# A change to a kernel

A Trainium2 kernel in raw Bass. Each change is traced through the code before it is run; then its result is given, and at the end why.

## The inputs

From the reference program:

~~~python
D_MODEL = 1024
BATCH = 1
SEQ = 256
DEPTH = 2
EPS = 1e-6
D_FF = 2816
CONV_WIDTH = 4
D_RG = D_MODEL // 2
RG_BLOCKS = 8
RG_C = 8.0
ML_HEADS = 4
D_ML = D_MODEL // 2
ML_HEAD_DIM = D_ML // ML_HEADS
ML_CHUNK = 128
D_AB_IN = 2 * D_RG + 4 * D_ML + 2 * ML_HEADS
NSA_HEADS = 16
NSA_GROUPS = 4
NSA_HEAD_DIM = 64
NSA_KV = NSA_GROUPS * NSA_HEAD_DIM
NSA_WIDTH = NSA_HEADS * NSA_HEAD_DIM
CMP_BLOCK = 32
CMP_STRIDE = 16
CMP_HIDDEN = 256
SEL_BLOCK = 64
SEL_TOPN = 8
WINDOW = 256
NSA_QBLOCK = 64
NSA_BRANCHES = 3
D_NSA_IN = NSA_WIDTH + 6 * NSA_KV + NSA_BRANCHES * NSA_HEADS
FORCED_SCORE = 1e6
N_EVEN = (DEPTH + 1) // 2
N_ODD = DEPTH // 2
DEPTH_2 = 1
CTX_LEN = 256
GRID_W = 64
POOL_WINDOWS = (2, 4, 8, 16)
POOL_WIDTH = D_MODEL // 2
POOL_GROUP = POOL_WIDTH // len(POOL_WINDOWS)
RET_HEADS = 4
RET_DK = 128
RET_DV = 256
RET_CHUNK = 128
ROPE_BASE = 10000.0
QK_WIDTH = RET_HEADS * RET_DK
V_WIDTH = RET_HEADS * RET_DV
OFF_POOL = 0
OFF_Q = OFF_POOL + POOL_WIDTH
def setup_inputs(seed=0):
    out = dict(first_inputs(seed))
    for name, value in second_inputs(seed + 1).items():
        if name != "x":
            out[name + "_2"] = value
    return out
def setup_inputs(seed=0):
    import zlib
    import numpy as np
    out = dict(_drawn_inputs(seed))
    spreads = {}
    factors = {'rg_b_r': 27.541,
     'rg_b_i': 8.0,
     'ml_conv_b': 5.144,
     'ml_b_i': 64.0,
     'nsa_pe_k': 8.0,
     'nsa_k_b1': 39.263,
     'nsa_v_b1': 7.943,
     'nsa_b_gate': 4.309,
     'norm_mix_g_2': 7.103,
     'norm_ffn_g_2': 36.376,
     'pool_scale_2': 3.134,
     'ret_norm_g_2': 24.036,
     'final_g_2': 7.757}
    for name, (base, spread) in spreads.items():
        noise = np.random.default_rng([zlib.crc32(name.encode()), seed]).standard_normal(out[name].shape)
        drawn = base * np.exp(spread * noise) if base else spread * noise
        out[name] = __import__('jax').numpy.asarray(drawn.astype(out[name].dtype))
    for name, factor in factors.items():
        out[name] = (out[name] * factor).astype(out[name].dtype)
    return out
~~~

## The kernel

This version passes the check below. Parts that the changes do not touch are left out, as marked.

~~~python
import concourse.bass as bass
from concourse import mybir
import numpy as np
# ... lines 4 to 9 stand in the diff
AX = mybir.AxisListType
P = 128
T = 256
TT = T // P
D = 1024
KD = D // P
# ... lines 16 to 19 left out
TILE = 2048
# ... lines 21 to 44 left out
VISITS = [(2, "c"), (3, "c"), (4, "cx")] + [(b, "x") for b in (1, 2, 3, 0)]
# ... lines 46 to 50 left out
        self.sem, self.base = sem, 0
    def at(self, n):
        return self.sem, n + self.base
# ... lines 54 to 56 left out
    def __call__(self, ins):
        self.counter.base += 1
        ins.then_inc(self.counter.sem, 1)
        self.eng.wait_ge(self.counter.sem, self.counter.base)
class Arena:
# ... lines 62 to 68 stand in the diff
        return t[:, :]
def sbuf_plan(nc):
    base = (nc.sbuf_base + 31) // 32 * 32
    end = nc.sbuf_usable_end // 32 * 32
    ring_end = base + (RAW + 2 * SPLIT) * TILE * 4
    keep = end - (3 * 8192 + 4256)
    return base, ring_end, keep, end
class Modulation:
    def __init__(self, kernel):
        self.k = kernel
        self.at = kernel.ring_end + 80384
        work = Arena(kernel.nc, "mod", self.at, kernel.ring_end + 80 * 1024)
# ... lines 81 to 83 left out
        work = Arena(kernel.nc, "modrows", kernel.ring_end + 36 * 1024, kernel.keep)
        self.rows = [work(f"row{i}", 512) for i in range(2)]
        self.ready, self.copied, self.turned, self.made = kernel.counters("mod_ready", "mod_row", "mod_turned", "mod_made")
    def keep(self, act, at):
        kept, (self.moved,) = at("condw", 14, 32 * KD + 2), self.k.counters("mod_moved")
# ... lines 89 to 110 left out
class Context:
    def __init__(self, kernel):
        self.k, nc = kernel, kernel.nc
        work = kernel.arena("context")
        self.hcT = tuple(work(f"hcT{n}", 2048, dt=F32R).rearrange("p (k t) -> p k t", k=KD) for n in ("high", "low"))
        work.at += 3 * 8192
        self.rows = work("in", TT * D).rearrange("p (t d) -> p t d", t=TT)
        work.at += 8192
        self.scaled_rows = work("scaled", TT * D).rearrange("p (t d) -> p t d", t=TT)
        self.bias = work("ada_b", 48)
        work.at = kernel.ring_end + 80 * 1024
# ... lines 122 to 127 left out
        (self.here, self.squared, self.var, self.scaled, self.turned, self.mods, self.modulated, self.high, self.low
         ) = kernel.counters("ctx_here", "ctx_squared", "ctx_var", "ctx_scaled", "ctx_turned", "ctx_mods", "ctx_modulated",
                             "ctx_high", "ctx_low")
        self.ss = kernel.stat[:, 0:TT]
    def sync(self, sp):
# ... lines 133 to 135 left out
        for dst, name in ((self.rope.rearrange("p s t n -> p (s t n)"), "rope"), (self.pscale, "pool_scale"),
                          (self.rnorm, "ret_norm"), (self.rcol.rearrange("p t s -> p (t s)"), "ret_col")):
            sp.dma_start(dst, self.k.dram[name]).then_inc(self.here.sem, 16)
        sp.dma_start(self.lg, self.k.dram["decay"].partition_broadcast(P).rearrange("p a d -> p (a d)")).then_inc(self.here.sem, 16)
    def scalar_rows(self, act):
        s_ = self.k.nc.scalar
# ... lines 142 to 146 left out
        s_.activation(self.ss, self.ss, ACT.Sqrt, scale=1.0 / D, bias=self.k.eps).then_inc(self.var.sem, 1)
        act.wait_ge(*self.var.at(2))
        s_.activation(self.scaled_rows[:, 1, :], self.rows[:, 1, :], ACT.Copy, scale=self.ss[:, 1:2]).then_inc(self.scaled.sem, 1)
    def vector_rows(self, dve):
        v_, k = self.k.nc.vector, self.k
        dve.wait_ge(*self.here.at(16 * 7))
        dve.wait_ge(*k.modulation.made.at(10))
        v_.tensor_tensor(k.modT[:, 0:40, :], k.modT[:, 0:40, :], self.bias[:, 0:40].unsqueeze(2).to_broadcast([P, 40, 2]), ALU.add
# ... lines 155 to 179 left out
    def vector_columns(self, dve):
        v_, g = self.k.nc.vector, self.k
# ... lines 182 to 186 left out
        def lows(b):
            dve.wait_ge(*self.high.at(2 * b + 2))
            for k in (2 * b, 2 * b + 1):
                v_.tensor_tensor(self.hcT[1][:, k, :], self.turned_part(k), self.hcT[0][:, k, :].bitcast(F32), ALU.subtract
                                 ).then_inc(self.low.sem, 1)
# ... lines 192 to 197 left out
class Kernel:
    def __init__(self, nc, dram, out):
# ... lines 200 to 202 left out
        rings = Arena(nc, "ring", self.base, self.ring_end)
        self.raw = rings("raw", RAW * TILE)
        self.high = rings("high", SPLIT * TILE, dt=F32R)
        self.low = rings("low", SPLIT * TILE, dt=F32R)
        keep = Arena(nc, "keep", self.keep, self.end)
        self.x = keep("x", KD * T).rearrange("p (k t) -> p k t", k=KD)
        self.xw = Arena(nc, "alias", keep.at, keep.at + 8192)("xT", KD * T).rearrange("p (k t) -> p k t", k=KD)
        self.spare_at = keep.at + 8192
        self.xT = tuple(keep(f"xT{n}", KD * T, dt=F32R).rearrange("p (k t) -> p k t", k=KD) for n in ("high", "low"))
# ... lines 212 to 226 left out
        self.retired, self.blocks, self.update, self.closing = [], ExitStack(), None, None
        self.block = self.blocks.enter_context(nc.Block())
        self.loaded = [self.counter(f"raw_loaded{s}") for s in range(RAW)]
        self.high_done, self.low_done, self.released = self.counters("high_made", "low_made", "tile_released")
        self.act_chain = self.counter("act_chain")
        self.dve_chain = self.counter("dve_chain")
        (self.kept,) = self.counters("x_kept")
        (self.product_done, self.added, self.xhigh, self.xlow, self.squared, self.reduced, self.summed, self.var,
         self.root) = self.counters("x_product", "x_added", "x_high", "x_low", "x_squared", "x_reduced", "x_summed",
# ... lines 236 to 265 left out
    def counters(self, *names):
        return [self.counter(n) for n in names]
    def arena(self, tag, whole=False):
        return Arena(self.nc, tag, self.base + RAW * TILE * 4 if whole else self.ring_end, self.keep)
    def raw_slot(self, n):
        at = (n - N_TILES + 4) % RAW * TILE
        return self.raw[:, at:at + TILE]
    def parts(self, n):
        at = (self.highs(n) - (N_TILES - len(WHOLE)) + 1) % SPLIT * TILE
        return self.high[:, at:at + TILE], self.low[:, at:at + TILE]
# ... lines 276 to 301 left out
    def make_lows(self, pool, used_end):
        end = min(used_end + SPLIT, self.first + self.tiles)
        def low(n, loop=0):
# ... lines 305 to 311 left out
            self.nc.gpsimd.tensor_tensor(low_, self.raw_slot(n), high.bitcast(F32), ALU.subtract
                                         ).then_inc(self.low_done.sem, 1)
        n = self.next_low
        while n < end:
            turns = (end - n) // RAW
            if turns >= 2 and not any(n <= i < n + turns * RAW for i in WHOLE):
                with pool.Fori(0, turns) as turn:
                    for s in range(RAW):
                        low(n + s, turn * RAW)
                n += turns * RAW
            else:
                low(n)
                n += 1
        self.next_low = end
    def make_low_quarter(self, pool, n, quarter):
        high, low = self.parts(n)
        cut = slice(quarter * TILE // 4, (quarter + 1) * TILE // 4)
# ... lines 329 to 331 left out
        ins = self.nc.gpsimd.tensor_tensor(low[:, cut], self.raw_slot(n)[:, cut], high[:, cut].bitcast(F32), ALU.subtract)
# ... lines 333 to 370 left out
        v_ = self.nc.vector
# ... lines 372 to 396 left out
    def low_dve(self, dve, b, gain):
        dve.wait_ge(*self.xhigh.at(2 * b + 2))
        for k in (2 * b, 2 * b + 1):
            self.nc.vector.scalar_tensor_tensor(self.xT[1][:, k, :], self.banked(b)[:, k % 2, :], gain[:, k:k + 1],
                                                self.xT[0][:, k, :].bitcast(F32), ALU.mult, ALU.subtract
# ... lines 402 to 412 left out
    def spread_act(self, act, gain, chunks=range(KD)):
        for k in chunks:
            act.wait_ge(*self.added.at(2 * (k // 2) + 2))
            self.nc.scalar.activation(self.xT[0][:, k, :], self.banked(k // 2)[:, k % 2, :], ACT.Copy, scale=gain[:, k:k + 1]
# ... lines 417 to 435 left out
    def root_act(self, act, bank):
        act.wait_ge(*self.summed.at(1))
        self.nc.scalar.activation(self.R, self.psum[bank][:, 0:T], ACT.Sqrt, scale=1.0 / D, bias=self.eps
# ... lines 439 to 448 left out
    def columns_dve(self, dve, bank, turned, made):
        dve.wait_ge(*turned.at(1))
        self.nc.vector.tensor_copy(self.rcol.unsqueeze(2),
# ... lines 452 to 469 left out
    def cols_product(self, pe, g0, tile, actT, kn, b0, ready=None, done=None, banks=None):
        done = done or self.product_done
        for i in range(kn // 2):
# ... lines 473 to 475 left out
            for j in range(KD):
                if banks and i == j % 2 == 0:
                    pe.wait_ge(*banks(j // 2))
                for kk in range(2):
                    at = kk * D + j * P
# ... lines 481 to 489 left out
        nc, ps = self.nc, self.psum
# ... lines 491 to 532 left out
        self.update = ("copy", 4, None)
    def ffn(self, g0, gain, beside=None, skip=0, early=None, fill=()):
        nc, ps = self.nc, self.psum
        v_, s_ = nc.vector, nc.scalar
# ... lines 537 to 555 left out
        bank = lambda i, up: ps[2 * (i % 2) + up]
# ... lines 557 to 574 left out
        def _(pe):
            def gate_up(i, second, loop):
# ... lines 577 to 580 left out
                high, low = self.parts(n)
# ... lines 582 to 597 left out
            def down(i, loop, start, stop):
                n = tile_d(i)
                self.need(pe, n, 3 * loop)
                high, low = self.parts(n)
# ... lines 602 to 697 left out
        def _(dve):
            if first:
                high, low = self.parts(g0)
# ... lines 701 to 714 left out
                for i in (1, 2):
                    high, low = self.parts(g0 + i)
# ... lines 717 to 731 left out
            def step(i, loop=0):
# ... lines 733 to 740 left out
                v_.tensor_tensor(h[1], pair(i, 1), h[0].bitcast(F32), ALU.subtract).then_inc(hlow.sem, 1)
# ... lines 742 to 757 left out
        self.update, self.closing = ("half", 4, None), tile_d(N - 1)
# ... lines 759 to 818 left out
        self.cols = work("cols", 16).rearrange("p (n c) -> p n c", c=4)
# ... lines 820 to 827 left out
    def load_constants(self, sp):
        for dst, name in ((self.taps.rearrange("p m k -> p (m k)"), "ab_taps"), (self.cols.rearrange("p n c -> p (n c)"), "ab_cols"),
                          (self.wif.rearrange("p k f -> p (k f)"), "ab_if"), (self.bif, "ab_b"), (self.bound, "ab_mask"),
                          (self.sel, "ab_sel"), (self.modulation.cond.rearrange("p k s -> p (k s)"), "cond"), (self.modulation.pick, "ada_pick")):
            sp.dma_start(dst, self.dram[name]).then_inc(self.small.sem, 16)
    def prepare_scalar(self, act):
        s_, y = self.nc.scalar, self.lam_work[0]
# ... lines 835 to 839 left out
    def prepare_vector(self, dve):
        v_, link = self.nc.vector, Chain(dve, self.dve_chain)
# ... lines 842 to 846 left out
        v_.scalar_tensor_tensor(y, s1, -1.0, mx, ALU.mult, ALU.subtract).then_inc(self.lam1.sem, 1)
        dve.wait_ge(*self.wsplit.at(1))
        v_.tensor_tensor(self.wif_parts[1], self.wif, self.wif_parts[0].bitcast(F32), ALU.subtract).then_inc(self.wsplit.sem, 1)
# ... lines 850 to 853 left out
    def ab(self):
        nc, ps, G = self.nc, self.psum, G_AB
        v_, s_ = nc.vector, nc.scalar
        self.begin_stage()
        taps, cols, bif, bound, sel, mod = self.taps, self.cols, self.bif, self.bound, self.sel, self.modulation
# ... lines 859 to 866 left out
        work.at = self.constants_end
# ... lines 868 to 884 left out
        def over(name, at, n, parts=P, dt=F32):
# ... lines 886 to 909 left out
        bank = lambda n: ps[BANK[n]]
# ... lines 911 to 941 left out
        def _(pool):
# ... lines 943 to 949 left out
            g_.tensor_tensor(xc_parts[1], xc, xc_parts[0].bitcast(F32), ALU.subtract).then_inc(xcl.sem, 1)
# ... lines 951 to 1088 left out
        def _(act):
            def tap(n):
                act.wait_ge(*freed.at(n + 1))
                src = xa[:, n, 0:T] if n < 4 else qk[:, n - 4, 0:T]
                s_.activation(bank(n)[:, 0:T], src, ACT.Identity, scale=taps[:, n, 0:1], bias=taps[:, n, 4:5]).then_inc(tapped.sem, 1)
# ... lines 1094 to 1146 left out
            for c in range(4):
                s_.activation(a[:, c, :], r[:, c, :], ACT.Exp, scale=negc[:, c:c + 1])
                s_.activation(uP[c], r[:, c, :], ACT.Tanh, scale=posc[:, c:c + 1]).then_inc(decays.sem, 1)
            act.wait_ge(*turned.at(1))
            s_.activation(aCol, ps[5][:, 0:8], ACT.Copy)
            s_.activation(em, ps[5][:, 8:16], ACT.Exp, scale=-1.0).then_inc(colsr.sem, 1)
# ... lines 1153 to 1172 left out
            for t in range(TT):
                act.wait_ge(*done.at(17 + t))
                s_.activation(v1[:, t, :, 0:128], bank(16 + t)[:, :].rearrange("p (h d) -> p h d", h=4), ACT.Copy,
                              scale=self.rcol[:, t:t + 1]).then_inc(vmade.sem, 1)
# ... lines 1177 to 1190 left out
            s_.activation(rt, ssP, ACT.Sqrt, scale=1.0 / ML_DH, bias=self.eps).then_inc(n2.sem, 1)
            mod_made(act, 5)
            high(14)
            for t in (1, 0):
                act.wait_ge(*done.at(20))
                s_.activation(bank(18 + t)[:, :], bank(18 + t)[:, :], ACT.Sigmoid, scale=self.rcol[:, t:t + 1]).then_inc(omade.sem, 1)
            high(15)
            act.wait_ge(*turn2.at(1))
            for c in range(4):
                s_.activation(yB[0][:, 4 + c, :], ps[c // 2][:, (c % 2) * T:(c % 2 + 1) * T], ACT.Copy,
                              scale=cols[:, 3, c:c + 1]).then_inc(yhigh.sem, 1)
# ... lines 1202 to 1205 left out
        def _(dve):
# ... lines 1207 to 1213 left out
            def evict(n):
                dve.wait_ge(*done.at(n + 1))
                dst = xa[:, n, 3:] if n < 4 else qk[:, n - 4, 3:] if n < 12 else ga[:, n - 12, :]
                v_.tensor_tensor(dst, bank(n)[:, 0:T], self.R, ALU.mult).then_inc(freed.sem, 1)
            def convolve(n):
                dve.wait_ge(*tapped.at(n + 1))
                src, dst = (xa[:, n, :], xc[:, n, :]) if n < 4 else (qk[:, n - 4, :], qc[:, n - 4, :])
# ... lines 1221 to 1241 left out
            v_.scalar_tensor_tensor(ex, mn, 2.0, fr, ALU.mult, ALU.subtract).then_inc(r1.sem, 1)
# ... lines 1243 to 1301 left out
            v_.tensor_tensor(yA[1], r, yA[0].bitcast(F32), ALU.subtract).then_inc(ydone.sem, 1)
# ... lines 1303 to 1319 left out
        self.update, self.closing = ("one", 4, None), G + AB_OUT[3]
# ... lines 1321 to 1328 left out
    def load_nsa_constants(self, sp):
        w2, pe_, b1, gw, gb, causal, cm, blocks, small = self.nsa_small
        for dst, name in ((pe_, "nsa_pe"), (gw.rearrange("p k n -> p (k n)"), "nsa_gw"),
# ... lines 1332 to 1334 left out
            sp.dma_start(dst, self.dram[name]).then_inc(small.sem, 16)
        sp.dma_start(gb, self.dram["nsa_gb"].partition_broadcast(P).rearrange("p a d -> p (a d)")).then_inc(small.sem, 16)
    def nsa(self):
        nc, ps, G = self.nc, self.psum, G_NSA
        v_, s_ = nc.vector, nc.scalar
# ... lines 1340 to 1346 left out
        work.at = self.nsa_small_end
# ... lines 1348 to 1382 left out
        bank = lambda n: ps[BANK[n]]
        before = lambda n: max([m for m in range(n) if BANK[m] == BANK[n]], default=-1)
# ... lines 1385 to 1419 left out
        def _(pe):
# ... lines 1421 to 1530 left out
            def values(n):
# ... lines 1532 to 1541 left out
                for t in range(TT):
                    for b in range(2):
                        col = br * 256 + (2 * (c // 4) + b) * 64
# ... lines 1545 to 1557 left out
        def _(act):
# ... lines 1559 to 1592 left out
            s_.activation(s2, s2, ACT.Exp, scale=SC).then_inc(cexp.sem, 1)
# ... lines 1594 to 1613 left out
            for t in range(TT):
                act.wait_ge(*vdone.at(t + 1))
                s_.activation(vv[:, t, :], ps[1 + t][:, :], ACT.Copy, scale=self.rcol[:, t:t + 1]).then_inc(vready.sem, 1)
# ... lines 1617 to 1636 left out
        def _(dve):
# ... lines 1638 to 1640 left out
            v_.tensor_tensor(gw_parts[1], gw, gw_parts[0].bitcast(F32), ALU.subtract).then_inc(gsplit.sem, 1)
# ... lines 1642 to 1673 left out
            for a in range(2):
                both = hid[1][:, :, 2 * a:2 * a + 2, :].rearrange("p c b n -> p c (b n)")
                v_.tensor_copy(hidR[:, a], both.unsqueeze(2).to_broadcast([P, 2, 4, 32])).then_inc(repl.sem, 1)
# ... lines 1677 to 1689 left out
            v_.tensor_tensor(flat, flat, mx.unsqueeze(2).to_broadcast([P, 32, 16]), ALU.subtract).then_inc(mxs.sem, 1)
# ... lines 1691 to 1701 left out
            v_.tensor_tensor(flat, flat, co.unsqueeze(2).to_broadcast([P, 32, 16]), ALU.mult).then_inc(csum.sem, 1)
# ... lines 1703 to 1705 left out
            for a in range(2):
                v_.tensor_tensor(Vbd[:, a, :, :], R[:, a, :].unsqueeze(1).to_broadcast([P, 8, 64]),
                                 blocks.unsqueeze(2).to_broadcast([P, 8, 64]), ALU.mult).then_inc(vbd.sem, 1)
# ... lines 1709 to 1716 left out
            def o_low(j):
                dve.wait_ge(*ohigh.at(2 * j + 2))
                for k in (2 * j, 2 * j + 1):
                    v_.tensor_tensor(self.xT[1][:, k, :], ps[j][:, (k % 2) * T:(k % 2 + 1) * T],
                                     self.xT[0][:, k, :].bitcast(F32), ALU.subtract).then_inc(olow.sem, 1)
# ... lines 1722 to 1744 left out
        self.update, self.closing = ("one", 4, None), G + 17
    def softplus_tail(self, link, y, mx, s1, s2, q_):
        v_ = self.nc.vector
# ... lines 1748 to 1762 left out
    def second(self):
        nc, ps, G = self.nc, self.psum, G_SECOND
        v_, s_ = nc.vector, nc.scalar
# ... lines 1766 to 1768 left out
        def at(name, kb, cols, dt=F32):
            return Arena(nc, f"mix2_{name}", self.ring_end + 1024 * kb - 64 * (kb >= 16), self.keep)(name, cols, dt=dt)
# ... lines 1771 to 1794 left out
        S = at("S", 72, 2048).rearrange("p (s h e) -> p s h e", s=2, h=4)
# ... lines 1796 to 1798 left out
        units = [(v, b, who) for v, (b, whose) in enumerate(VISITS) for who in whose]
# ... lines 1800 to 1804 left out
        both, shaped, lgy, lge, lgr = self.counters("s2_root_both", "s2_shaped", "s2_lgy", "s2_lge", "s2_lg")
        cw, kw, cs, cse, qkt, qke = self.counters("cx_w", "cx_kw", "cx_S", "cx_S_out", "rt_qk_turned", "rt_qkT")
        roped, dpre, dexp, dec, qdm = self.counters("rt_roped", "rt_D_arg", "rt_D", "rt_dec", "rt_qd")
        sc_, pt_, y_, ye, yvar, yroot, yn, tn, rsc, rhigh, rlow = self.counters(
            "rt_scores", "rt_P", "rt_y", "rt_y_out", "rt_var", "rt_root", "rt_yn", "rt_turned", "rt_gated", "rt_high", "rt_low")
        pd, pde, pm, phigh, plow, pout, pmul = self.counters("pl_d", "pl_dT", "pl_m", "pl_high", "pl_low", "pl_out", "pl_gated")
        gate, gfree, rout, merged, mhigh, mlow = self.counters("mg_gate", "mg_gate_out", "mg_ret", "mg_sum", "mg_high", "mg_low")
# ... lines 1812 to 1826 left out
        def _(pe):
            def unit(n):
                v, b, who = units[n]
                if n == 0:
                    pe.wait_ge(*c.low.at(4))
                if n >= 2:
                    pe.wait_ge(*freed.at(2 * n - 2))
                self.moving_cols(pe, [ps[(2 * n + t) % 4][:, :] for t in range(TT)], G, 2 * v, hcT if who == "c" else self.xT,
                                 done, n + 1 == NU or units[n + 1][0] != v, {0: c.low, FIRST_X: self.xlow}.get(n))
            def column(n):
                tile = gate_tile(n)
                if n < 4:
                    pe.wait_ge(*freed.at(2 * NU - 3 + n))
                else:
                    pe.wait_ge(*gfree.at(n - 3))
                w = self.ring_tile(pe, G, tile)
                self.stationary_cols(ps[n % 4][:, 0:T], w, n % 2, self.xT).then_inc(gate.sem, 1)
                if n % 2:
                    self.give_back(tile)
# ... lines 1846 to 1890 left out
            column(0)
            column(1)
            scores(0)
            scores(1)
            column(2)
            column(3)
            retained(0)
            scores(2)
            column(4)
            column(5)
            retained(1)
            scores(3)
            for h in (2, 3):
                column(4 + h)
                retained(h)
            column(8)
# ... lines 1907 to 1914 left out
            column(9)
            column(10)
            column(11)
# ... lines 1918 to 1924 left out
            column(12)
# ... lines 1926 to 1935 left out
            column(13)
            column(14)
            column(15)
            pe.wait_ge(*rlow.at(KD))
            self.cols_product(pe, G, POOL_OUT, mT, 4, 4, done=pout)
            for n in range(16, 24):
                column(n)
# ... lines 1943 to 1946 left out
        def _(act):
# ... lines 1948 to 1950 left out
            def evict(n):
                v, b, who = units[n]
                for t in range(TT):
# ... lines 1954 to 1959 left out
                    elif b == 2:
                        ins = s_.activation(kc[:, t, :] if who == "c" else qkn[:, t, 512:], src, ACT.Copy, scale=KS)
# ... lines 1962 to 1964 left out
            def column(n):
                act.wait_ge(*gate.at(n + 1))
                s_.activation((gnT, gpT, grT)[n // 8][:, n % 8, :], ps[n % 4][:, 0:T], ACT.Silu if n < 8 else ACT.Sigmoid
                              ).then_inc(gfree.sem, 1)
# ... lines 1969 to 1973 left out
            for k in range(KD):
                ins = s_.activation(sq2[:, k, :], self.x[:, k, :], ACT.Square, scale=self.gains[:, 8, k:k + 1])
# ... lines 1976 to 1981 left out
            s_.activation(R2, R2, ACT.Sqrt, scale=1.0 / D, bias=self.eps).then_inc(self.var.sem, 1)
# ... lines 1983 to 1993 left out
            for s in range(2):
                for h in range(4):
                    s_.activation(wfb[:, s, h, :], rcol[:, :, s], ACT.Exp, scale=lg[:, 4 * s + h:4 * s + h + 1]).then_inc(cw.sem, 1)
# ... lines 1997 to 1999 left out
            for s in range(2):
                for h in range(4):
                    s_.activation(qd[:, s, h, :], rows_[:, s, :], ACT.Exp, scale=lg[:, 4 * s + h:4 * s + h + 1]).then_inc(dec.sem, 1)
# ... lines 2003 to 2028 left out
            for h, tile in enumerate((17, 18)):
                column(2 * h)
                column(2 * h + 1)
                high(tile)
            retained(0)
            column(4)
            column(5)
            high(19)
            retained(1)
            column(6)
            retained(2)
            column(7)
            high(21)
            retained(3)
            column(8)
# ... lines 2044 to 2049 left out
            column(9)
            high(22)
            column(10)
            column(11)
            high(23)
            act.wait_ge(*pm.at(1))
            for g in range(4):
                s_.activation(mT[0][:, g, :], ps[6 + g // 2][:, (g % 2) * T:(g % 2 + 1) * T], ACT.Copy, scale=pscale[:, g:g + 1]
                              ).then_inc(phigh.sem, 1)
            column(12)
# ... lines 2060 to 2065 left out
            column(13)
            high(24)
            retained_high(2)
            column(14)
            retained_high(3)
            column(15)
            high(25, 26, 27)
            for n in range(16, 24):
                column(n)
# ... lines 2075 to 2083 left out
        def _(dve):
# ... lines 2085 to 2097 left out
            def low(k):
                dve.wait_ge(*self.xhigh.at(k + 1))
                v_.scalar_tensor_tensor(self.xT[1][:, k, :], sq[:, k, :], self.modT[:, k, 0:1], self.xT[0][:, k, :].bitcast(F32),
                                        ALU.add, ALU.subtract).then_inc(self.xlow.sem, 1)
            for k in range(KD):
                v_.scalar_tensor_tensor(sq[:, k, :], self.x[:, k, :], self.gA[:, 3, k:k + 1], R2, ALU.mult, ALU.mult
                                        ).then_inc(shaped.sem, 1)
                if k:
                    low(k - 1)
            low(KD - 1)
# ... lines 2108 to 2110 left out
            v_.scalar_tensor_tensor(y, s1, -1.0, mx, ALU.mult, ALU.subtract).then_inc(lgy.sem, 1)
# ... lines 2112 to 2123 left out
            for t in range(TT):
                cos, sin = (rope[:, s, t, :].unsqueeze(1).to_broadcast([P, 8, 64]) for s in range(2))
# ... lines 2126 to 2130 left out
                v_.tensor_tensor(lo, ra, rb, ALU.subtract)
# ... lines 2132 to 2171 left out
            for t in range(TT):
                for h in range(4):
                    n = 4 * t + h
                    last = v_.tensor_scalar(yv[:, t, h, :], yv[:, t, h, :], mv[:, n, 0:1], mv[:, n, 1:2], ALU.subtract, ALU.mult)
            last.then_inc(yn.sem, 1)
            for g in range(4):
                dve.wait_ge(*phigh.at(2 * (g // 2) + 2))
                v_.scalar_tensor_tensor(mT[1][:, g, :], ps[6 + g // 2][:, (g % 2) * T:(g % 2 + 1) * T], pscale[:, g:g + 1],
                                        mT[0][:, g, :].bitcast(F32), ALU.mult, ALU.subtract).then_inc(plow.sem, 1)
            dve.wait_ge(*gfree.at(8))
            def retained_low(b):
                dve.wait_ge(*rhigh.at(2 * b + 2))
                for k in (2 * b, 2 * b + 1):
                    v_.tensor_tensor(rT[1][:, k, :], ps[4 + b][:, (k % 2) * T:(k % 2 + 1) * T], rT[0][:, k, :].bitcast(F32),
                                     ALU.subtract).then_inc(rlow.sem, 1)
# ... lines 2187 to 2199 left out
            def merged_low(b):
                dve.wait_ge(*mhigh.at(b + 1))
                v_.tensor_tensor(two(mgT[1], b), ps[b][:, :], two(mgT[0], b).bitcast(F32), ALU.subtract).then_inc(mlow.sem, 2)
# ... lines 2203 to 2217 left out
        self.update, self.closing = ("gate", 4, self.modT[:, 16:24, 0]), G + OUT + 3
    def peer(self):
        nc, ps, G, mod = self.nc, self.psum, G_PEER, self.modulation
        v_, s_, g_ = nc.vector, nc.scalar, nc.gpsimd
        self.begin_stage()
        N = PEER_KEYS
        N0, EXP_AT, TURN_AT, GATE_AT = 38, 32, 36, 104
        QUADS = T // 4
        a_at = self.keep - N * T * 4
        side = Arena(nc, "peerS", self.base, self.base + 4 * TILE * 4)
# ... lines 2228 to 2238 stand in the diff
        third = [third(f"GA3{n}", T, dt=F32R) for n in ("high", "low")]
        cell = lambda part, n: third[part] if n == N - 1 else GA[part][:, n % 2, :]
        A = Arena(nc, "peerA", a_at, self.keep)("A", N * T).rearrange("p (n t) -> p n t", t=T)
        last_tile = Arena(nc, "peerL", a_at, self.keep)("last", 2 * D, dt=F32R).rearrange("p (s n) -> p s n", s=2)
        halves_of = lambda m, part: last_tile[:, part, :] if m == 2 * N - 1 else (high, low)[part][:, m % 2, :]
        at = lambda name, kb, cols: Arena(nc, f"peerT_{name}", self.ring_end + 1024 * kb - 64 * (kb >= 16), self.keep)(name, cols)
        keys = at("keys", 0, TILE)
# ... lines 2246 to 2250 left out
        rank = Arena(nc, "peerR", self.ring_end + 32 * 1024, self.keep)
# ... lines 2252 to 2265 left out
        done, freed, here, sdone, sfree, xhigh, xlow = self.counters("pr_done", "pr_freed", "pr_here", "pr_scores", "pr_sfreed",
                                                                    "pr_xhigh", "pr_xlow")
        stored, here_iota, here_final, gate_made = self.counters("out_written", "pr_iota", "pr_final_g", "pr_gate_made")
        tk1, tk2, tk3, tk4, tk5, shifted = self.counters("tk_sub", "tk_exp", "tk_ready", "tk_turned", "tk_T", "tk_shifted")
        loaded = self.counters("ex_loaded0", "ex_loaded1", "ex_loaded2")
# ... lines 2271 to 2276 stand in the diff
            "out_inverse", "out_gained", "out_high_half", "out_low_half", "ex_last_low")
        xt = self.x.rearrange("p k t -> p (k t)").rearrange("p (t h d) -> p t h d", t=TT, h=2)
        x_rows = self.x.rearrange("p k t -> p (k t)").rearrange("p (t d) -> p t d", t=TT)
# ... lines 2280 to 2287 stand in the diff
        def weighted(n):
            return min(max(4 * (n - N0), 0), T)
        @self.block.sync
        def _(sp):
# ... lines 2292 to 2297 left out
            for m in range(2 * N):
                if m >= 3:
                    sp.wait_ge(*made_low.at(2 * (m - 3) + 2))
                half = slice(0, D) if m < N else slice(D, 2 * D)
# ... lines 2302 to 2305 left out
                if m == N + 16:
                    sp.wait_ge(*gc.at(2))
                    sp.dma_start(final, self.dram["final_g"].partition_broadcast(P).rearrange("p a d -> p (a d)")
# ... lines 2309 to 2315 left out
        def _(pool):
            self.make_lows(pool, N_TILES)
            for m, h in ((m, h) for m in range(2 * N) for h in range(2)):
                if m < 2 * N - 1:
                    cut = slice(h * 512, (h + 1) * 512)
                    pool.wait_ge(*made_high.at(2 * m + h + 1))
                    g_.tensor_tensor(low[:, m % 2, cut], xraw[:, m % 3, cut], high[:, m % 2, cut].bitcast(F32),
                                     ALU.subtract).then_inc(made_low.sem, 1)
            pool.wait_ge(*here_final.at(16))
            for t in range(TT):
                pool.wait_ge(*tailed.at(2 * t + 1))
                g_.tensor_tensor(xt[:, t, 0, :], xt[:, t, 0, :], final[:, 0:512], ALU.mult).then_inc(finaled.sem, 1)
        @self.block.tensor
        def _(pe):
# ... lines 2330 to 2339 left out
            def up(n):
                if n >= 2:
                    pe.wait_ge(*gelued.at(n - 1))
                    if weighted(n - 2):
                        pe.wait_ge(*upmult.at(n - 2 - N0))
                for h in range(2):
                    pe.wait_ge(*made_low.at(2 * n + h + 1))
                    for k in range(4 * h, 4 * h + 4):
                        last = self.product(ps[n % 2][:, 0:T], [u[:, n % 2, k * P:(k + 1) * P] for u in (high, low)],
                                            [x[:, k, :] for x in self.xT], k == 0, k == KD - 1)
                    last.then_inc(used.sem, 1)
            def quad(q):
                pe.wait_ge(*wrows.at(q + 1))
# ... lines 2353 to 2362 stand in the diff
                pe.wait_ge(*gal.at(n + 1))
                for h in range(2):
                    pe.wait_ge(*made_low.at(2 * m + h + 1))
                    for t in range(TT):
                        last = self.product(ps[4 + 2 * t + h][:, :], [g[:, n % 2, t * P:(t + 1) * P] for g in GA],
                                            [v[:, m % 2, h * 512:(h + 1) * 512] for v in (high, low)], n == 0, n == N - 1)
# ... lines 2369 to 2400 left out
            for n in range(N):
# ... lines 2402 to 2410 left out
                if N0 <= n < N0 + QUADS:
                    if n == N0:
                        pe.wait_ge(*tk5.at(3))
                    quad(n - N0)
                if n == GATE_AT:
                    pe.wait_ge(*wcopied.at(QUADS))
                    pe.wait_ge(*wmult.at(QUADS))
# ... lines 2418 to 2440 left out
        def _(act):
# ... lines 2442 to 2461 left out
                    ins = s_.activation(ps[n % 2][:, 0:w], ps[n % 2][:, 0:w], ACT.Gelu)
                if w < T:
                    ins = s_.activation(A[:, n, w:], ps[n % 2][:, w:T], ACT.Gelu)
                ins.then_inc(gelued.sem, 1)
            def copy_weights(q):
# ... lines 2467 to 2474 stand in the diff
                if 2 <= n < N - 1:
                    act.wait_ge(*used.at(2 * N + 2 * (n - 2) + 2))
                if weighted(n):
                    act.wait_ge(*upmult.at(n - N0))
# ... lines 2479 to 2506 left out
                    for h in range(2):
                        split(1, h)
            scores_out(3)
            split(2, 0)
# ... lines 2511 to 2518 stand in the diff
                if n == GATE_AT:
                    act.wait_ge(*gr.at(1))
                    for b in range(2):
                        s_.activation(g2[:, b * 512:(b + 1) * 512], ps[2 + b][:, :], ACT.Copy).then_inc(gc.sem, 1)
                if n == N - 3:
                    act.wait_ge(*wmult.at(QUADS))
# ... lines 2525 to 2536 left out
            def square(i):
                t, cut = PIECES[i]
                act.wait_ge(*weighed.at(i + 1))
                s_.activation(spill[:, cut], x_rows[:, t, cut], ACT.Square, scale=1.0 / 32,
# ... lines 2541 to 2553 left out
            for t in range(TT):
                act.wait_ge(*finaled.at(t + 1))
                act.wait_ge(*inverted.at(t + 1))
                s_.activation(xt[:, t, 0, :], xt[:, t, 0, :], ACT.Copy, scale=rstd[:, t:t + 1]).then_inc(ended_act.sem, 1)
        @self.block.vector
        def _(dve):
            link = Chain(dve, self.dve_chain)
            def top16(rows, src, spare, values, index):
# ... lines 2562 to 2570 left out
                for r in rows:
                    last = v_.max(values[:, r, 8:16], spare[:, r - n0, :])
                link(last)
                for r in rows:
                    last = v_.max_index(index[:, r, 8:16], values[:, r, 8:16], spare[:, r - n0, :])
# ... lines 2576 to 2588 stand in the diff
                dve.wait_ge(*wcopied.at(w // 4))
                v_.tensor_tensor(A[:, n, 0:w], ps[n % 2][:, 0:w], A[:, n, 0:w], ALU.mult).then_inc(upmult.sem, 1)
            def weigh_stored(q):
                n = N0 + q + 1
# ... lines 2593 to 2600 stand in the diff
            def x_low(k):
                dve.wait_ge(*xhigh.at(k + 1))
                v_.scalar_tensor_tensor(self.xT[1][:, k, :], xs[:, k, :], self.modT[:, 24 + k, 0:1],
                                        self.xT[0][:, k, :].bitcast(F32), ALU.add, ALU.subtract).then_inc(xlow.sem, 1)
            for k in range(KD):
# ... lines 2606 to 2613 left out
            jot = jot_.unsqueeze(1).unsqueeze(1).to_broadcast([P, 4, 16, 16])
            jot_there = jot_bank.unsqueeze(1).unsqueeze(1).to_broadcast([P, 4, 16, 16])
            pairs = val.rearrange("p (r s) k -> p r s k", s=2)
            ids = idf.rearrange("p (r s) k -> p r s k", s=2)
            for b in range(4):
# ... lines 2619 to 2621 left out
                link(v_.tensor_tensor(cand.rearrange("p r (i j) -> p r i j", i=16),
                                      pairs[:, r, 0, :].unsqueeze(3).to_broadcast([P, 4, 16, 16]),
                                      pairs[:, r, 1, :].unsqueeze(2).to_broadcast([P, 4, 16, 16]), ALU.add))
                top16(range(4 * b, 4 * b + 4), cand, cspare, best, pos)
                if b == 3:
                    for t in range(TT):
                        sums = best.rearrange("p (b t h) k -> p t b h k", b=4, t=TT)[:, t]
                        v_.tensor_tensor(weight[:, 8 * t:8 * t + 8].rearrange("p (b h) k -> p b h k", b=4), sums,
                                         sums[:, :, :, 0:1].to_broadcast([P, 4, 2, 16]), ALU.subtract).then_inc(tk1.sem, 1)
# ... lines 2631 to 2639 left out
                for part, (which, out) in enumerate(((hi, i1), (lo, i2))):
                    link(v_.tensor_tensor(eq, which[:, r].unsqueeze(3).to_broadcast([P, 4, 16, 16]), jot_there if b else jot,
                                          ALU.is_equal))
                    link(v_.tensor_tensor(eq, eq, ids[:, r, part, :].unsqueeze(2).to_broadcast([P, 4, 16, 16]), ALU.mult))
                    link(v_.tensor_reduce(out.rearrange("p (t b h) k -> p t b (h k)", t=TT, b=4)[:, :, b],
                                          eq.rearrange("p (t h) k j -> p t (h k) j", t=TT), AX.X, ALU.add))
            dve.wait_ge(*tk2.at(1))
            link(v_.tensor_reduce(sm, weight, AX.X, ALU.add))
            link(v_.reciprocal(sm, sm))
# ... lines 2649 to 2656 stand in the diff
                unit_rows(q)
            def split_low(n):
                dve.wait_ge(*gah.at(n + 1))
                v_.tensor_tensor(cell(1, n), A[:, n, :], cell(0, n).bitcast(F32), ALU.subtract).then_inc(gal.sem, 1)
            for n in range(N0, N):
# ... lines 2662 to 2666 left out
                q = n - N0
                if q < QUADS:
                    weigh_stored(q)
                    if q + 4 < QUADS:
# ... lines 2671 to 2676 left out
            for n in range(2, N):
                split_low(n)
                if n == N // 2:
                    dve.wait_ge(*gc.at(2))
                    dve.wait_ge(*here_final.at(16))
                    link(v_.tensor_copy(gain_bank, final[:, 512:]))
            for h in range(2):
                m, cut = 2 * N - 1, slice(h * 512, (h + 1) * 512)
                dve.wait_ge(*made_high.at(2 * m + h + 1))
                v_.tensor_tensor(halves_of(m, 1)[:, cut], xraw[:, m % 3, cut], halves_of(m, 0)[:, cut].bitcast(F32), ALU.subtract
# ... lines 2687 to 2741 left out
def rows_tiles(w):
    r = w.shape[0] // 256
    return [w[256 * i:256 * (i + 1)].reshape(2, P, D).transpose(1, 0, 2).reshape(P, TILE) for i in range(r)]
def tiles_of(block):
    return [block[:, i:i + TILE] for i in range(0, block.shape[1], TILE)]
# ... lines 2747 to 2752 left out
        both = np.concatenate([w_gu[:, 256 * i:256 * (i + 1)], w_gu[:, D_FF + 256 * i:D_FF + 256 * (i + 1)]], 1)
# ... lines 2754 to 2757 left out
def rg_tile(w_r, w_i):
# ... lines 2759 to 2763 left out
    return out.reshape(P, TILE)
# ... lines 2765 to 2771 left out
def layout(x, ffn1_norm, ffn1_w_gu, ffn1_w_down, mix_norm, ffn2_norm, ffn2_w_gu, ffn2_w_down, ab_w_in,
# ... lines 2773 to 2812 left out
    pw = np.zeros((P, TILE), np.float32)
# ... lines 2814 to 2817 left out
    s_tiles.append(peer_keys_2[0].transpose(3, 0, 1, 2).reshape(P, TILE))
# ... lines 2819 to 2822 left out
    v = peer_v_2[0].reshape(P, P, D)
    experts = np.concatenate([u.transpose(1, 3, 2, 0).reshape(P, P, D), v.transpose(1, 0, 2)], 2)
# ... lines 2825 to 2856 left out
    row, col = np.repeat(np.arange(rows, dtype=np.float32), 64), np.tile(np.arange(64, dtype=np.float32), rows)
    inv = np.float32(10000.0) ** (-np.arange(32, dtype=np.float32) / 32)
    ang = np.concatenate([row[:, None] * inv, col[:, None] * inv], 1).astype(np.float32)
# ... lines 2860 to 2883 left out
OUT_SHAPE = (1, T, D)
# ... lines 2885 to 2898 left out
~~~

## The check

Each version is built for the chip and then run in the instruction-level simulator with its race detector on. The run must end, and the outputs must be finite and agree with the reference within bounds. A version can fail by a data race, a semaphore race, a deadlock, NaN or inf, wrong values, a read of memory that it has not written, or a refusal by the build. The simulator fills memory that was never written with NaN and refuses most reads of bytes that still belong to an earlier tile.

## Change 1, to the kernel above

~~~diff
--- before.py
+++ after.py
@@ -4,6 +4,7 @@
 from contextlib import ExitStack
 F32 = mybir.dt.float32
 F32R = mybir.dt.float32r
+F16 = mybir.dt.float16
 U32 = mybir.dt.uint32
 ALU = mybir.AluOpType
 ACT = mybir.ActivationFunctionType
@@ -62,7 +63,7 @@
     def __init__(self, nc, tag, start, end):
         self.nc, self.tag, self.at, self.end = nc, tag, start, end
     def __call__(self, name, cols, parts=P, dt=F32):
-        size = (cols * 4 + 31) // 32 * 32
+        size = (cols * (2 if dt == F16 else 4) + 31) // 32 * 32
         t = self.nc.alloc_sbuf_tensor_at(f"{self.tag}_{name}", [parts, cols], dt, offset=self.at)
         self.at += size
         assert self.at <= self.end, (self.tag, name, self.at, self.end)
@@ -2228,11 +2229,12 @@
         high = side("high", 2 * D, dt=F32R).rearrange("p (s n) -> p s n", s=2)
         low = side("low", 2 * D, dt=F32R).rearrange("p (s n) -> p s n", s=2)
         g2 = Arena(nc, "peerG2", side.at, a_at)("g2", D)
-        O1 = side("O1", 16 * P).rearrange("p (q n) -> p q n", q=16)
-        O2 = side("O2", 16 * P).rearrange("p (q n) -> p q n", q=16)
+        units_at = side.at
+        O1, O2 = side("O1", 16 * P), side("O2", 16 * P)
         side = Arena(nc, "peerS2", side.at, a_at)
         xraw = side("raw", 3 * D).rearrange("p (s n) -> p s n", s=3)
         GT, I1T, I2T = (side(n, T) for n in ("GT", "I1T", "I2T"))
+        SCALE, LOW_ACT = 2.0 ** 14, 3
         GA = [side(f"GA{n}", 2 * T, dt=F32R).rearrange("p (b t) -> p b t", b=2) for n in ("high", "low")]
         iota = side("iota", P)
         third = Arena(nc, "peerG3", self.base + 28 * 1024, a_at)
@@ -2271,6 +2273,7 @@
         made_high, made_low, used = self.counters("ex_high", "ex_low", "ex_used")
         gelued, upmult = self.counters("ex_gelu", "ex_up_weighted")
         wrows, wmm, wcopied, wmult = self.counters("w_rows", "w_product", "w_copied", "w_multiplied")
+        whit, wlow, wpart = self.counters("w_hit", "w_low_rows", "w_low_part")
         gah, gal, gr, gc = self.counters("ex_ga_high", "ex_ga_low", "ex_gate_row", "ex_gate")
         scaled, xturned, xcopied, banked, weighed, tailed, meaned, root2, inverted, finaled, ended_act, ended_dve, last_low = self.counters(
             "pr_x_scaled", "out_x_turned", "out_x", "out_product", "out_sum", "out_square", "out_mean", "out_root",
@@ -2280,8 +2283,11 @@
         X_AT = 108
         squares, rstd = self.stat[:, 16:21], self.stat[:, 21:23]
         PIECES = [(0, slice(0, 512)), (0, slice(512, 1024)), (1, slice(0, 512)), (1, slice(512, 768)), (1, slice(768, 1024))]
-        final = O1.rearrange("p q n -> p (q n)")[:, D:2 * D]
-        spill = O2.rearrange("p q n -> p (q n)")[:, 0:1024]
+        final, spill = O1[:, D:2 * D], O2[:, 0:1024]
+        units = Arena(nc, "peerU", units_at, units_at + 4 * TILE * 2)
+        uhigh, ulow, ucol = (units(n, 16 * P, dt=F16).rearrange("p (q n) -> p q n", q=16) for n in ("high", "low", "col"))
+        GL, GH = units("GL", T), units("GH", T, dt=F16)
+        hits = [ps[4 + i][:, :].rearrange("p (j n) -> p j n", j=4) for i in range(2)]
         counts = ps[6][:, 0:P]
         jot_bank = ps[7][:, 0:16]
         gain_bank = ps[0][:, :]
@@ -2353,10 +2359,11 @@
                 if q >= 2:
                     pe.wait_ge(*wcopied.at(q - 1))
                     pe.wait_ge(*wmult.at(q - 1))
+                pe.wait_ge(*wlow.at(q + 1))
                 for j in range(4):
-                    o = 4 * (q % 4) + j
-                    last = nc.tensor.matmul(ps[2 + q % 2][:, j * P:(j + 1) * P], O1[:, o, :], O2[:, o, :],
-                                            start=True, stop=True)
+                    o, out = 4 * (q % 4) + j, ps[2 + q % 2][:, j * P:(j + 1) * P]
+                    nc.tensor.matmul(out, uhigh[:, o, :], ucol[:, o, :], start=True, stop=False)
+                    last = nc.tensor.matmul(out, ulow[:, o, :], ucol[:, o, :], start=False, stop=True)
                 last.then_inc(wmm.sem, 1)
             def down(n):
                 m = N + n
@@ -2467,8 +2474,14 @@
                 act.wait_ge(*wmm.at(q + 1))
                 n = N0 + q + 1
                 s_.activation(A[:, n:, 4 * q:4 * q + 4],
-                              ps[2 + q % 2][:, :].rearrange("p (j i) -> p i j", j=4)[:, n:, :], ACT.Copy
+                              ps[2 + q % 2][:, :].rearrange("p (j i) -> p i j", j=4)[:, n:, :], ACT.Copy, scale=1 / SCALE
                               ).then_inc(wcopied.sem, 1)
+            def low_rows(q):
+                act.wait_ge(*whit.at(q + 1))
+                for j in range(LOW_ACT):
+                    last = s_.activation(ulow[:, 4 * (q % 4) + j, :], hits[q % 2][:, j, :], ACT.Copy,
+                                         scale=GL[:, 4 * q + j:4 * q + j + 1])
+                last.then_inc(wlow.sem, 1)
             def split_weighted(n):
                 if n >= N:
                     return
@@ -2511,8 +2524,16 @@
             for n in range(N):
                 gelu(n)
                 split(n + 2, 1)
+                if n == N0 - 1:
+                    act.wait_ge(*wpart.at(1))
+                    low_rows(0)
+                    low_rows(1)
+                if n == N0:
+                    low_rows(2)
                 if N0 <= n < N0 + QUADS:
                     copy_weights(n - N0)
+                    if n + 3 < N0 + QUADS:
+                        low_rows(n - N0 + 3)
                 if n == EXP_AT:
                     act.wait_ge(*tk1.at(2))
                     s_.activation(weight, weight, ACT.Exp).then_inc(tk2.sem, 1)
@@ -2576,13 +2597,16 @@
                 link(last)
             def unit_rows(q):
                 o = slice(4 * (q % 4), 4 * (q % 4) + 4)
-                v_.tensor_tensor(O2[:, o, :], counts.unsqueeze(1).to_broadcast([P, 4, P]),
-                                 I2T[:, 4 * q:4 * q + 4].unsqueeze(2).to_broadcast([P, 4, P]), ALU.is_equal)
-                for j in range(4):
-                    t = 4 * q + j
-                    last = v_.tensor_scalar(O1[:, 4 * (q % 4) + j, :], counts, I1T[:, t:t + 1], GT[:, t:t + 1],
-                                            ALU.is_equal, ALU.mult)
-                last.then_inc(wrows.sem, 1)
+                every = counts.unsqueeze(1).to_broadcast([P, 4, P])
+                column = lambda a: a[:, 4 * q:4 * q + 4].unsqueeze(2).to_broadcast([P, 4, P])
+                if q >= 2:
+                    dve.wait_ge(*wlow.at(q - 1))
+                v_.tensor_tensor(hits[q % 2], every, column(I1T), ALU.is_equal).then_inc(whit.sem, 1)
+                v_.tensor_tensor(ucol[:, o, :], every, column(I2T), ALU.is_equal)
+                dve.wait_ge(*whit.at(q + 1))
+                for j in range(LOW_ACT, 4):
+                    v_.tensor_scalar(ulow[:, 4 * (q % 4) + j, :], hits[q % 2][:, j, :], GL[:, 4 * q + j:4 * q + j + 1], None, ALU.mult)
+                v_.tensor_tensor(uhigh[:, o, :], hits[q % 2], column(GT), ALU.mult).then_inc(wrows.sem, 1)
             def weigh_up(n):
                 w = weighted(n)
                 dve.wait_ge(*gelued.at(n + 1))
@@ -2593,8 +2617,8 @@
                 dve.wait_ge(*wcopied.at(q + 1))
                 dve.wait_ge(*gelued.at(n))
                 a = A[:, 0:n, 4 * q:4 * q + 4]
-                v_.tensor_tensor(a, ps[2 + q % 2][:, :].rearrange("p (j i) -> p i j", j=4)[:, 0:n, :], a, ALU.mult
-                                 ).then_inc(wmult.sem, 1)
+                v_.scalar_tensor_tensor(a, ps[2 + q % 2][:, :].rearrange("p (j i) -> p i j", j=4)[:, 0:n, :], 1 / SCALE, a,
+                                        ALU.mult, ALU.mult).then_inc(wmult.sem, 1)
             for b in range(4):
                 self.add_dve(dve, b)
             self.root_dve(dve)
@@ -2649,8 +2673,12 @@
             v_.tensor_tensor(weight, weight, sm.unsqueeze(2).to_broadcast([P, 16, 16]), ALU.mult).then_inc(tk3.sem, 1)
             dve.wait_ge(*tk4.at(1))
             for b, dst in enumerate((GT, I1T, I2T)):
-                v_.tensor_copy(dst, ps[2 + b // 2][:, (b % 2) * T:(b % 2 + 1) * T]).then_inc(tk5.sem, 1)
+                v_.tensor_scalar(dst, ps[2 + b // 2][:, (b % 2) * T:(b % 2 + 1) * T], 1.0 if b else SCALE, None, ALU.mult
+                                 ).then_inc(tk5.sem, 1)
             dve.wait_ge(*tk5.at(3))
+            link(v_.tensor_copy(GH, GT))
+            v_.tensor_tensor(GL, GT, GH, ALU.subtract).then_inc(wpart.sem, 1)
+            dve.wait_ge(*wpart.at(1))
             dve.wait_ge(*here_iota.at(16))
             link(v_.tensor_copy(counts, iota))
             for q in range(4):
~~~

### Trace

1. The diff in order.
- `F16` is added, and `Arena` sizes fp16 at 2 bytes.
- `O1`, `O2` become flat 8192-byte tiles, with `units_at` at their start.
- `SCALE` is 16384 and `LOW_ACT` is 3.
- New semaphores are `whit`, `wlow` and `wpart`.
- `units` aliases O1/O2 with `uhigh`, `ulow`, `ucol`, `GL`, `GH`. `hits` is ps[4] and ps[5].
- `quad` waits on `wlow` and runs two fp16 matmuls per j into ps[2+q%2].
- `copy_weights` scales by 1/SCALE, and `low_rows(q)` is new on ScalarE.
- The ScalarE loop calls `low_rows` at n=37, at n=38, and then three quads ahead.
- `unit_rows` is rewritten, `weigh_stored` folds in 1/SCALE, GT is scaled, and GH and GL are made.

2. Space. `units` runs from `units_at` to +4*2048*2 = 16384 bytes, exactly O1+O2. The tiles take 3*4096 + 1024 + 512 = 13824, so they fit. `final` is O1 bytes 4096..8191, which is `ulow`. Its DMA is at m=144 behind `gc.at(2)`. ScalarE makes gc after `gr`, and PE passes GATE_AT=104 only with `wcopied.at(64)` and `wmult.at(64)`, so every quad is finished. `spill` is bytes 8192..12287, `ucol`, and is written behind `weighed`, later still. The aliases hold.

3. Numbers. Softmax weights are at most 1, so GT is at most 16384, inside fp16. GH is fp16(GT) and GL is the remainder. `uhigh` gets hits*GT rounded to fp16, equal to GH at a hit, and `ulow` gets GL there. The product with the 0/1 `ucol` sums to about GT. The index rows keep factor 1.0. Both consumers, ScalarE's columns n: and VectorE's 0:n, multiply by 1/SCALE once. Values agree.

4. Accumulation flags. For each j, start=True,stop=False is followed directly by start=False. The next j's start clears the bank's written bits but not its data, and j's pair is already complete. No sum is lost.

5. Operand rules. `hits` is fp32, so the VectorE write into PSUM is 4 bytes wide. Each `tensor_tensor` takes one PSUM input (`counts` or `hits`) and one from SBUF. fp16 outputs go to SBUF only. Both matmul operands are fp16. GL columns are fp32 [P,1] scalars. Nothing printed is refused.

6. First writes. VectorE writes GT under tk5 and waits `tk5.at(3)`. GH goes through `link`, then GL increments `wpart`. VectorE waits on it, and ScalarE waits on it at n=37 before `low_rows(0)`. VectorE alone fills row j=3 of each `ulow` group and ScalarE fills 0..2. PE waits `wrows.at(q+1)` and `wlow.at(q+1)`, so all four rows exist.

7. Can this lock? VectorE's prologue makes hits 0 and 1 freely, and `unit_rows(2)` waits `wlow.at(1)`. ScalarE at n=37 does low_rows 0 and 1. At n=38 it does low_rows(2) after `whit.at(3)`, which needed only wlow 1. Then copy_weights(0) waits for quad 0, whose wrows(1) and wlow(1) exist. low_rows(3) needs whit 4, and that needed wlow 2, already present.
Middle, n=60: q=22 and low_rows(25) needs whit 26. VectorE makes it at n=59 after weigh_stored(21), which needs wcopied 22 (ScalarE, n=59) and gelued 59. It also needs wlow 24, from n=58. Last: low_rows(63) comes at n=98, and n=99 to 101 add none. Each wait points back in time and the totals are 64 each. No cycle appears in the printed lines.

8. Reuse of the four SBUF groups. low_rows(q'+3) follows copy_weights(q'), which waited `wmm.at(q'+1)`; its group's old reader was quad q'-1, done. VectorE's unit_rows(q+4) follows weigh_stored(q), whose `wcopied` implies quad q is done. Safe.

9. Reuse of `hits`. For q=2, VectorE overwrites ps[4] after `wlow.at(1)`, so ScalarE has finished low_rows(0). VectorE's own older reads, in `unit_rows(0)`, are covered by its wait `whit.at(2)` in `unit_rows(1)`, for a later VectorE instruction. `down` writes banks 4 and 5 only after all quads. Earlier users of these banks are partly in left-out lines and are not guessed at.

10. Who is in bank 4 just after whit reaches 1? Two engines wait for the same increment. ScalarE's `act.wait_ge(*whit.at(q + 1))` releases three activations reading `hits[q%2][:, j, :]`, j=0..2. VectorE runs `ucol`, passes `dve.wait_ge(*whit.at(q + 1))`, then reads `hits[q % 2][:, j, :]` for j=3 and the whole `hits[q % 2]` for `uhigh`. Is there an edge between those reads? VectorE's next wlow wait is `wlow.at(q - 1)` inside the following unit_rows, about older quads. ScalarE has no wait on wrows. Nothing orders them.

11. Do two reads matter? The Trainium skill's PSUM page says ScalarE and VectorE on one bank and quadrant at once raise PSUM_COLLISION, reads against reads and disjoint columns included, and that colliding readers mostly get wrong data. Both engines span all 128 partitions, so every quadrant is shared.
The surrounding code respects this. `weigh_stored` reads columns 0:n of ps[2+q%2] and updates A[:,0:n], while ScalarE copies columns n:. Between these two the data alone needs no order, yet `wcopied.at(q+1)`, by which VectorE also learns that quad q is done, orders them. `low_dve` waits for both halves of a bank (`2 * b + 2`) before reading the first.

12. Overlap in time. For q=0 and 1, ScalarE reaches n=37 perhaps long after VectorE has read, or perhaps not; order is accidental. For q=2, ScalarE is normally already waiting on whit 3 in low_rows(2), so its three reads start during `ucol` and may run into the j=3 and `uhigh` reads. Missing order exists on every quad.

13. Weighing. Space, values, flags, slot reuse and progress all close. The open fault is the unordered pair of reads in bank 4 (or 5), by ScalarE in `low_rows` and VectorE in `unit_rows`, first at q=0. If the race detector counts read-read bank conflicts as the chip does, it reports that before any output. The remaining doubt is whether it counts them. The forecast is a PSUM bank conflict.

Verdict before the run: it fails with a data race (chance of passing: 31 in 100).

### Result

The version failed with a data race.

~~~text
PsumBankConflict: PSUM bank conflict (core 0): Activation READ(bank4) and the earlier DVE READ(bank4) both use PSUM bank 4, partitions 0-31, and nothing orders them: the earlier instruction is DVE instruction #1160 and engine Activation is only synchronized with DVE instructions through #1157.
Prior Instruction I-22447 : DVE TensorTensor out=[dt.float16@peerU_high_10947_set:[[2048, 128], [1, 512]]] in=[dt.float32@bank4_set:[[512, 128], [1, 512]], dt.float32@peerS2_GT_10914_set:[[256, 128], [1, 4], [0, 128]]] op=AluOpType.mult  update:S[w_rows]++1
Current Instruction I-19721 : ACT Activation wait:S[w_hit]>=1 out=[dt.float16@peerU_low_10948_set:[[2048, 128], [1, 128]]] in=[dt.float32@bank4_set:[[512, 128], [1, 128]], 0, dt.float32@peerU_GL_10950_set:[[256, 128], [1, 1]], 0] func=ActivationFunctionType.Copy 
~~~

## Trying a fix

Steps 10 and 11 found this fault. The current Activation waits only `w_hit` >= 1, DVE #1157; the earlier DVE #1160 is the `uhigh` multiply that increments `w_rows`, reading bank 4. ScalarE can wait on `wrows`; ordering it the other way would make VectorE's prologue wait for ScalarE's n=37.

~~~diff
--- before.py
+++ after.py
@@ -2478,5 +2478,5 @@
                               ).then_inc(wcopied.sem, 1)
             def low_rows(q):
-                act.wait_ge(*whit.at(q + 1))
+                act.wait_ge(*wrows.at(q + 1))
                 for j in range(LOW_ACT):
                     last = s_.activation(ulow[:, 4 * (q % 4) + j, :], hits[q % 2][:, j, :], ACT.Copy,
~~~

`wrows` is incremented by VectorE's last read of `hits[q % 2]`, so both its reads precede ScalarE's three, and `wlow.at(q - 1)` still guards the overwrite. `wrows` and `whit` reach q+1 inside the same `unit_rows(q)` with no ScalarE wait between them, so no new cycle arises. The remaining risk is a conflict that this one hid, in earlier users of banks 4 and 5 or in the fp16 path; it looks small. Chance of passing: 86 in 100.

The patched version passed the check.

The run confirms that the patched order satisfies the check; the patched version was not run on a chip. The patch cures the fault and gives up the overlap of `low_rows(q)` with the rest of `unit_rows(q)`. "would make VectorE's prologue wait for ScalarE's n=37" is no difference: `unit_rows(2)` already waits there for `wlow.at(1)`.

## Why change 1 failed

The deciding rule comes from the message and the Trainium skill's PSUM page: two engines may not use one bank and quadrant unordered, even when both only read. Before the change ScalarE had no part in making the unit rows: VectorE alone read `counts` and filled `O1` and `O2`, in SBUF.

A run on a chip can go wrong. The PSUM page reports that overlapping ScalarE and VectorE reads of one bank and quadrant raise `PSUM_COLLISION` and mostly return wrong data. Whether these reads overlap in time on a chip was not tested; the missing order is certain.

The trace in hindsight. Steps 10 and 11 decided it, and the first run settles step 13's doubt whether the checker counts two reads.

Step 5 is false in "Each `tensor_tensor` takes one PSUM input": `v_.tensor_tensor(GL, GT, GH, ALU.subtract)` takes both inputs from SBUF. No instruction there takes two inputs from PSUM, so its conclusion stands.

Step 7 is false in "gelued 59": `weigh_stored(21)` has n = 38 + 21 + 1 = 60 and waits `gelued.at(60)`, met after `gelu(59)`. The conclusion there stands, and the patched version's run shows no deadlock.

Step 12's "normally already waiting on whit 3" was a guess. `wlow.at(1)` releases VectorE while ScalarE still has `low_rows(1)`, `split(40, 0)`, `gelu(38)` and `split(40, 1)` before `low_rows(2)`. Step 9 left earlier users of the banks open; the patched version shows no fault there in the simulator.

To carry over. When two of TensorE, ScalarE and VectorE use one PSUM bank and quadrant, check that their accesses there are ordered, reads against reads and disjoint columns included; a wait on the tile's producer alone leaves two readers unordered.
